# A change to a kernel

A Trainium2 kernel in raw Bass. Each change is traced through the code before it is run; then its result is given, and at the end why.

## The inputs

From the reference program:

~~~python
D_MODEL = 1024
BATCH = 1
SEQ = 512
DEPTH = 2
HEAD_DIM = 64
ROPE_DIMS = HEAD_DIM // 4
ROPE_THETA = 500000.0
Q_BLOCK = 128
CONV_W = 3
CONV_WIDTH = 512
DIFF_HEADS = 4
DIFF_V_DIM = 2 * HEAD_DIM
NSA_HEADS = 8
NSA_GROUPS = 2
NSA_HPG = NSA_HEADS // NSA_GROUPS
CMP_BLOCK = 32
CMP_STRIDE = 16
SEL_BLOCK = 64
SEL_TOPK = 16
N_LOCAL_SEL = 2
WINDOW = 512
PHI_HIDDEN = 128
BRANCH_WIDTH = 512
N_BRANCHES = 3
D_FF = 2816
ALPHA = (2 * DEPTH) ** 0.25
BETA = (8 * DEPTH) ** -0.25
LN_EPS = 1e-5
NEG = -1e30
BIG = 1e30
COL_SIZES = (CONV_WIDTH, CONV_WIDTH, CONV_WIDTH,
             DIFF_HEADS * 2 * HEAD_DIM, DIFF_HEADS * 2 * HEAD_DIM, DIFF_HEADS * DIFF_V_DIM,
             NSA_HEADS * HEAD_DIM, 6 * NSA_GROUPS * HEAD_DIM, N_BRANCHES * NSA_HEADS,
             N_BRANCHES * D_MODEL)
D_IN = sum(COL_SIZES)
SPLIT_POINTS = tuple(int(c) for c in np.cumsum(COL_SIZES)[:-1])
N_MIXERS = 2
N_A_LAYERS = (DEPTH + 1) // 2
N_B_LAYERS = DEPTH // 2
RMS_EPS = 1e-6
def setup_inputs(seed=0):
    out = dict(first_inputs(seed))
    for name, value in second_inputs(seed + 1).items():
        if name != "x":
            out[name + "_2"] = value
    return out
def setup_inputs(seed=0):
    import zlib
    import numpy as np
    out = dict(_drawn_inputs(seed))
    spreads = {}
    factors = {'diff_lambda': 2.957,
     'diff_subln': 6.569,
     'ffn_conv_b': 3.234,
     'a_gate_b_2': 8.0,
     'b_w1_2': 8.0,
     'b_w2_2': 8.0,
     'b_a0_2': 3.055,
     'b_a1_2': 3.023,
     'b_a2_2': 3.154,
     'b_gn_b_2': 8.0,
     'nsa_cmp_pos': 4.416,
     'a_conv_b_2': 3.256,
     'a_b_out_2': 3.48}
    for name, (base, spread) in spreads.items():
        noise = np.random.default_rng([zlib.crc32(name.encode()), seed]).standard_normal(out[name].shape)
        drawn = base * np.exp(spread * noise) if base else spread * noise
        out[name] = __import__('jax').numpy.asarray(drawn.astype(out[name].dtype))
    for name, factor in factors.items():
        out[name] = (out[name] * factor).astype(out[name].dtype)
    return out
~~~

## The kernel

This version passes the check below. Parts that the changes do not touch are left out, as marked.

~~~python
import concourse.bass as bass
from concourse import mybir
from concourse.alu_op_type import AluOpType as ALU
from contextlib import ExitStack
import math
import numpy as np
F32 = mybir.dt.float32
F32R = mybir.dt.float32r
ACT = mybir.ActivationFunctionType
AXX = mybir.AxisListType.X
P = 128
S = 512
# ... lines 13 to 56 left out
for _name, _n in (("ident", P), ("rot", P), ("maskneg", P), ("mean", P), ("cmask", ST * NCMP),
# ... lines 58 to 102 left out
NHR = D // HD
P2COL = {}
_at = 0
for _name, _n in (("ln", 2 * 6 * KT), ("mem_norm", KT), ("conv_w", 4 * KT), ("conv_b", KT), ("b_in", 2 * KT),
                  ("gate_b", 2 * KT), ("lam", KT), ("b_out", KT), ("mu", 6 * KT), ("w0", KT), ("a0", KT), ("k_k", KT),
                  ("k_a", KT), ("r_k", KT), ("gn_g", KT), ("gn_b", KT), ("rms_eps", 1), ("gn_eps", 1)):
    P2COL[_name] = (_at, _n)
    _at += _n
NPAR2 = _at
C2COL = {}
_at = 0
for _name, _n in (("mask1", 2 * P), ("mask2", 2 * P), ("upper", SUB), ("lower", SUB), ("reset", S), ("ones", P), ("sel", 2 * NHR - 2)):
    C2COL[_name] = (_at, _n)
    _at += _n
NCST2 = _at
UNITS = [("diff", qi, hp) for qi in range(ST) for hp in range(DH // 2)] + \
        [(b, qi, w) for b in (0, 1) for qi in range(ST) for w in range(HPG // 2)]
NU = len(UNITS)
HEADS_OF = [2 if kind == "diff" else 4 for kind, _, _ in UNITS]
HEADS_BEFORE = [sum(HEADS_OF[:u]) for u in range(NU + 1)]
NHEADS = HEADS_BEFORE[NU]
U_SEL = DH // 2 * ST
U_CS = U_SEL - ST
NGATE = 3 * KT
Y_N = 12 + KT
assert NU == NGATE
B_BR = B_MERGE + NGATE
def build(nc, a, out, stop=None):
    ctx = ExitStack()
    with ctx:
        def sb(name, shape, dt=F32):
            return ctx.enter_context(nc.sbuf_tensor(name, shape, dt))
        def sem(name):
            return ctx.enter_context(nc.semaphore(name))
        ps = ctx.enter_context(nc.psum_tensor("ps", [P, 8, 512], F32))
        def both(name, shape):
            base = -(-nc.sbuf_base // 32) * 32
            whole = sb(name, shape)
            return whole, nc.alloc_sbuf_tensor_at(name + "_r", shape, F32R, offset=base)
        ARENA = 73
        arena_base = -(-nc.sbuf_base // 32) * 32
        sb("arena", [P, ARENA, S])
        def over(name, first, n, dt=F32):
            return nc.alloc_sbuf_tensor_at(name, [P, n, S], dt, offset=arena_base + first * S * 4)[:]
        ring, RL = both("ring", [P, RING, CHUNK])
        RHF, RH = both("rounded", [P, RING, CHUNK])
        X, XL = over("X", 0, KT), over("X_lo", 0, KT, F32R)
        AH = over("source_hi", 8, KT, F32R)
        XH, XHF = AH, AH.bitcast(F32)
        Z = over("Z", 16, 28)
        PROB, PT = Z[:, 0:8, :], Z[:, 8:12, :]
        Y, YL = over("Y", 44, 12), over("Y_lo", 44, 12, F32R)
        SCR = Y[:, 4:12, :]
        YB = over("YB", 56, ST).rearrange("p t (h d) -> p t h d", h=DH)
        YC = over("YC", 60, ST).rearrange("p t (h d) -> p t h d", h=NH)
        DV = over("DV", 64, ST)
        def tiles(*parts):
            return [t[:, i, :] for t in parts for i in range(t.shape[1])]
        SWAP = over("SWAP", 68, 2)
        NB = NG * NCMP
        BLK = SCR[:, 0:4, :].rearrange("p t s -> p (t s)")[:, 0:2 * 2 * 8 * NB].rearrange("p (a h e b) -> p a h e b", a=2, h=2, e=8)
        HB = SCR[0:NB, 6, 0:2 * P].rearrange("p (a h) -> p a h", a=2)
        YH = tiles(over("Y_hi_a", 28, 4, F32R), over("Y_hi", 16, 8, F32R))
        YLs = tiles(over("Y_lo_a", 44, 4, F32R), over("Y_lo_b", 24, 4, F32R), over("Y_lo_c", 36, 4, F32R))
        RS = sb("RS", [P, S])
        G0 = tiles(over("G0_a", 68, 5), over("G0_b", 53, 3))
        GATES = G0 + tiles(over("G1_a", 64, 4), over("G1_b", 32, 4), over("G2_a", 48, 4), over("G2_b", 40, 2), over("G2_c", 52, 1)) + [RS[:]]
        M, ML = G0, tiles(over("M_lo_a", 68, 5, F32R), over("M_lo_b", 53, 3, F32R))
        MR = tiles(over("M_hi", 56, KT, F32R))
        T1 = over("T1", 60, KT)
        FH, FL, FHR = over("F", 16, FT), over("F_lo", 16, FT, F32R), over("F_hi", 16 + FT, FT, F32R)
        FHRF = FHR.bitcast(F32)
        T = over("T", 8, KT)
        N, NL = over("N", 56, KT), over("N_lo", 56, KT, F32R)
        ZL2 = over("Z_lo", 16, 28, F32R)
        HW, HL = over("H", 16, HALF), over("H_lo", 16, HALF, F32R)
        HR = over("H_hi", 16 + HALF, HALF, F32R)
        HRF = HR.bitcast(F32)
        PART = over("PART", 48, KT)
        MEMT, CST2T, RELU = over("MEM", 64, 4), over("CST2", 68, 4), over("RELU", 68, 4)
# ... lines 183 to 189 stand in the diff
        PAR = sb("PAR", [P, NPAR])
        H = sb("PHI", [P, 2, NG, NCMP])
        KCC = sb("KCC", [P, 32])
        VCC = sb("VCC", [32, NG, HD])
        CS = sb("CS", [P, ST, NH, NCMP])
        CM = sb("CM", [P, 4, ST * NH])
        AM = sb("AM", [P, 2, 4, 4])
        LAM = sb("LAM", [P, 2 * HD + 8])
        MS = sb("MS", [P, 2, ST * DH])
        LE = sb("LE", [P, 2, 2, 2, P + 2])
        def cst(name):
            c, n = CCOL[name]
            return CST[:, c:c + n]
        def par(name, i=0, n=None):
            c, m = PCOL[name]
            return PAR[:, c + i:c + (m if n is None else i + n)]
        landed = [sem(f"landed{j}") for j in range(RING)]
        used = sem("used")
        x_in = [sem(f"x_in{h}") for h in range(2)]
        cst_in = sem("cst_in")
        par_in = sem("par_in")
        x_ready = sem("x_ready")
        out_done = sem("out_done")
        zc = sem("zc")
        tokc = sem("tokc")
        gsig = sem("gsig")
        rot = sem("rot")
        rope = sem("rope")
        cmpin = sem("cmpin")
        cmp_step = sem("cmp_step")
        cs_step = sem("cs_step")
        cs_tr = sem("cs_tr")
        cs_pt = sem("cs_pt")
        cs_av = sem("cs_av")
        cs_out = sem("cs_out")
        lam_step = sem("lam_step")
        at_sc = sem("at_sc")
        at_max = sem("at_max")
        at_exp = sem("at_exp")
        at_comb = sem("at_comb")
        at_tr = sem("at_tr")
        at_pta, at_ptd = sem("at_pta"), sem("at_ptd")
        at_av = sem("at_av")
        at_out = sem("at_out")
        yb_step = sem("yb_step")
        ytr = sem("ytr")
        y_hi, y_lo = sem("y_hi"), sem("y_lo")
        const_r = sem("const_r")
        w_hi, w_lo = sem("w_hi"), sem("w_lo")
        sg = sem("sg")
        kv_swap = sem("kv_swap")
        mg = sem("mg")
        x1pre = sem("x1pre")
        x2pre = sem("x2pre")
        x1 = sem("x1")
        up_a = sem("up_a")
        up_c = sem("up_c")
        up_g = sem("up_g")
        up_h = sem("up_h")
        ln = {k: sem(f"ln_{k}") for k in ("dve", "xc", "qadd", "sums", "act", "y", "hi")}
        LN_DVE, LN_FIRST, LN_SUM, LN_VAR = 3, 1, 2, 3
        LN_SHIFT, LN_MEAN, LN_SQMEAN = 1, 2, 3
        LN_ACT, LN_MCOPY, LN_MSQ, LN_STD = KT + 3, KT + 1, KT + 2, KT + 3
        SQ = [T1[:, 4, :], T1[:, 5, :]]
        QSUM, SHIFT, MEAN = T1[:, 6, :], T1[:, 7, :], T1[:, 7, :]
        JUNK = sb("JUNK", [P, 1])
        PAR2 = sb("PAR2", [P, NPAR2])
        LRU = sb("LRU", [P, 4, KT])
        MID = sb("MID", [P, 3, KT, RC])
        YC_ADD = LE[:].rearrange("p a b c t -> p (a b c t)")[:, 0:HPG * HD]
        MN = MEMT.rearrange("p t n -> p (t n)").rearrange("p (k s) -> p k s", k=KT)
        CST2 = CST2T.rearrange("p t n -> p (t n)")
        MK = Z[:, 8:12, :].rearrange("p k s -> p (k s)").rearrange("p (k s) -> p k s", k=KT)
        MV = Z[:, 12:16, :].rearrange("p k s -> p (k s)").rearrange("p (k n) -> p k n", k=2)
        MNH, MNL = [t.rearrange("p t n -> p (t n)").rearrange("p (k s) -> p k s", k=KT) for t in (MEM_HI, MEM_LO)]
        MNHF = MNH.bitcast(F32)
        MP = T[:, 0:4, :].rearrange("p k s -> p (k s)").rearrange("p (u h s) -> p u h s", u=2, h=MH)
        SPARE = RHF[:].rearrange("p j (e s) -> p (j e) s", e=2)
        VSGF = VSG[:].rearrange("p t n -> p (t n)")
        CSF = CS[:].rearrange("p t h n -> p (t h n)")
# ... lines 270 to 317 left out
        GB = sb("GB", [P, KT])
# ... lines 319 to 356 left out
        def _(sp):
# ... lines 358 to 362 left out
            sp.dma_start(CST[:], a["cst"]).then_inc(cst_in, 16)
# ... lines 364 to 374 left out
        def _(pe):
# ... lines 376 to 382 left out
            def tile(t, k):
                return t[k] if isinstance(t, list) else t[:, k, :]
            def w(j, k):
                return ring[:, j, k * P:k * P + P]
            def wh(j, k):
                return RH[:, j, k * P:k * P + P]
            def wl(j, k):
                return RL[:, j, k * P:k * P + P]
            def first_quad(split, bank, hi, lo, ready, base, step=1, banks_free=None, lanes=RING - 1, before=None, skewed=False):
                def step_of(k, j):
                    pe.wait_ge(ready, base + step * (k + 1))
                    if k == 0:
                        pe.wait_ge(w_lo, split + (j + 1))
                        if banks_free is not None:
                            pe.wait_ge(banks_free[0], banks_free[1] + (j + 1))
                    ins = three(ps[:, bank + j, :], wh(j, k), wl(j, k), tile(hi, k), tile(lo, k), k == 0, k == KT - 1)
                    if k == KT - 1:
                        ins.then_inc(used, 1)
                if skewed:
                    for j in range(2):
                        for k in range(2):
                            step_of(k, j)
                    for j in range(2):
                        step_of(2, j)
                    for k in range(3):
                        step_of(k, 2)
                for k in range(3 if skewed else 0, KT):
                    if before is not None and k == before[0]:
                        before[1]()
                    for j in range(lanes):
                        step_of(k, j)
                for j in range(lanes, RING):
                    if banks_free is not None:
                        pe.wait_ge(banks_free[0], banks_free[1] + (j + 1))
                    product(split + j, j, bank + j, hi, lo)
            def product(split, j, bank, hi, lo, mid=None):
                pe.wait_ge(w_lo, split + 1)
                for k in range(KT):
                    if mid is not None and k == KT - 2:
                        mid()
                    ins = three(ps[:, bank, :], wh(j, k), wl(j, k), tile(hi, k), tile(lo, k), k == 0, k == KT - 1)
                ins.then_inc(used, 1)
            def tokens(split, j, part, n):
                pe.wait_ge(w_lo, split + 1)
                for t in range(ST):
                    for e in range(2):
                        k, c = 2 * part + e, slice(t * P, t * P + P)
                        ins = three(ps[:, t, 0:n], XH[:, k, c], XL[:, k, c], RH[:, j, e * 512:e * 512 + n],
                                    RL[:, j, e * 512:e * 512 + n], k == 0, k == KT - 1)
                ins.then_inc(used, 1)
            def shift(l, i):
                pe.wait_ge(ln["dve"], (l * 2 + i) * 3 + LN_FIRST)
                mm(ps[:, 4, :], cst("mean"), X[:, 0, :], start=True, stop=True).then_inc(ln["sums"], 1)
            def sums(l, i):
                at = l * 2 + i
                pe.wait_ge(ln["dve"], at * LN_DVE + LN_SUM)
                mm(ps[:, 4, :], cst("mean"), RS[:], start=True, stop=False)
                pe.wait_ge(ln["qadd"], at * (KT - 3) + KT - 3)
                mm(ps[:, 5, :], cst("mean"), QSUM, start=True, stop=False)
            def sums_of(l, i, n):
                at, last = l * 2 + i, n == KT - 1
                pe.wait_ge(ln["xc"], at * KT + n + 1)
                ins = mm(ps[:, 4, :], cst("mean"), X[:, n, :], start=False, stop=last)
                if last:
                    ins.then_inc(ln["sums"], 1)
                pe.wait_ge(ln["act"], at * LN_ACT + n + 1)
                ins = mm(ps[:, 5, :], cst("mean"), SQ[n % 2], start=False, stop=last)
                if last:
                    ins.then_inc(ln["sums"], 1)
            def scores(l, u):
                kind, qi, which = UNITS[u]
                W = (qi + 1) * P
                if u > 0:
                    pe.wait_ge(at_exp, l * NU + u)
                for m in ((0, 1, 2, 3) if kind == "diff" else (0, 2, 1, 3)):
                    if kind == "diff":
                        h, o = 2 * which + m // 2, (m % 2) * HD
                        q, k = Z[o:o + HD, Z_DQ + h, qi * P:W], Z[o:o + HD, Z_DK + h, 0:W]
                    else:
                        o, r = (m // 2) * HD, 2 * which + m % 2
# ... lines 463 to 469 stand in the diff
                t = HEADS_BEFORE[u] + i
                if i == 0:
                    if kind == "diff":
                        pe.wait_ge(at_comb, l * (NU // 3) + u + 1)
                    else:
                        pe.wait_ge(at_exp, l * NU + u + 1)
                if i >= 2:
                    pe.wait_ge(at_pta, l * 2 * NU + 2 * u + i - 1)
                elif U_CS <= u < U_SEL:
                    pe.wait_ge(cs_pt, l * ST + u - U_CS + 1)
                elif u > U_SEL:
                    pe.wait_ge(at_ptd, l * 2 * (NU - U_SEL) + 2 * (u - 1 - U_SEL) + i + 1)
                elif u > 0:
                    pe.wait_ge(at_pta, l * 2 * NU + 2 * (u - 1) + i + 1)
                m = 2 * i if kind == "diff" else i
                for kb in range(qi + 1):
                    ins = nc.tensor.transpose(ps[:, 4 + t % 2, kb * P:kb * P + P],
                                              PROB[:, (u % 2) * 4 + m, kb * P:kb * P + P], cst("ident"))
                ins.then_inc(at_tr, 1)
            def values(l, u, i):
                kind, qi, which = UNITS[u]
                t = HEADS_BEFORE[u] + i
                if i == 0:
                    if u == 0:
                        pe.wait_ge(cs_step, l * 4 + 2)
                    elif U_CS <= u < U_SEL:
                        pe.wait_ge(cs_out, l * ST + u - U_CS + 1)
                    else:
                        pe.wait_ge(at_out, l * NU + u)
                if i < 2:
                    pe.wait_ge(at_pta, l * 2 * NU + 2 * u + i + 1)
                else:
                    pe.wait_ge(at_ptd, l * 2 * (NU - U_SEL) + 2 * (u - U_SEL) + i - 1)
                for kb in range(qi + 1):
                    if kind == "diff":
                        h = 2 * which + i
                        o, v = ps[:, 6, i * P:i * P + P], DV[:, kb, h * P:h * P + P]
                    else:
                        c = kind * P + (i // 2) * HD
                        o, v = ps[:, 6, i * HD:i * HD + HD], VSG[:, kb, c:c + HD]
                    ins = mm(o, PT[:, t % 4, kb * P:kb * P + P], v, start=(kb == 0), stop=(kb == qi))
                ins.then_inc(at_av, 1)
            for l in range(DEPTH):
                Q = l * (CPL // RING)
                W0 = l * SPL
                first_quad(W0, 0, XH, XL, x_ready, l * 16, 2, (zc, l * C_Z), 2 if l == 0 else RING - 1)
                with pe.Fori(1, Z_DQ // RING) as i:
                    for j in range(RING):
                        pe.wait_ge(zc, l * C_Z + i * RING + (j + 1))
                        product(W0 + i * RING + j, j, j, XH, XL)
                def rotate(r0, r1):
                    for r in range(r0, r1):
                        if r >= 4:
                            pe.wait_ge(rope, l * NR + r - 3)
                        mm(ps[:, 4 + r % 4, :], cst("rot"), Z[:, ROPE_TILES[r], :], start=True, stop=True).then_inc(rot, 1)
                pe.wait_ge(cst_in, 16)
                pe.wait_ge(const_r, 1)
                for q in range(Z_DQ // RING, C_Z // RING):
                    for j in range(RING):
                        pe.wait_ge(zc, l * C_Z + q * RING + (j + 1))
                        product(W0 + q * RING + j, j, j, XH, XL)
                    if q > Z_DQ // RING:
                        rotate((q - 1) * RING - Z_DQ, q * RING - Z_DQ)
                pe.wait_ge(zc, l * C_Z + C_Z + 4)
                for j in range(RING):
                    tokens(W0 + (B_VSG + j), j, j, VSG_N)
                rotate(Z_KC - Z_DQ, NR)
                pe.wait_ge(tokc, l * 8 + 4)
                for j in range(2):
                    tokens(W0 + (B_DV + j), j, j, DH * P)
                pe.wait_ge(rope, l * NR + NR)
                pe.wait_ge(cmpin, l + 1)
                for c in range(C_PHI):
                    kv, j = c // 2, (B_PHI + c) % RING
                    arrived(Q + (B_PHI + c) // RING, j)
                    for e in range(8):
                        ins = mm(ps[0:NB, 4 + kv, 0:P], BLK[:, kv, c % 2, e, :], w(j, e),
                                 start=(c % 2 == 0 and e == 0), stop=(c % 2 == 1 and e == 7))
                    ins.then_inc(used, 1)
                tokens(W0 + n_split(B_DV2), 2, 2, DH * P)
                pe.wait_ge(cmp_step, l * 6 + 2)
                tokens(W0 + n_split(B_DV2 + 1), 3, 3, DH * P)
                for kv in range(2):
                    ins = nc.tensor.transpose(ps[:, 6, kv * NB:kv * NB + NB], HB[:, kv, :], cst("ident")[0:NB, 0:NB])
# ... lines 554 to 569 left out
                def turn_cs(u, qi):
                    pe.wait_ge(cs_step, l * 4 + 4)
                    pe.wait_ge(at_pta, l * 2 * NU + 2 * u)
                    for h in range(NH):
                        ins = nc.tensor.transpose(ps[0:NCMP, 4 + h // 4, (h % 4) * P:(h % 4) * P + P], CS[:, qi, h, :], cst("ident"))
# ... lines 575 to 601 left out
                for c in range(4):
                    for t in range(ST):
                        ins = nc.tensor.transpose(ps[:, c, t * P:t * P + P], YB[:, t, c, :], cst("ident"))
# ... lines 605 to 607 left out
                for c in range(4):
                    for t in range(ST):
                        ins = nc.tensor.transpose(ps[:, 4 + c, t * P:t * P + P],
                                                  YC[:, t, 2 * c:2 * c + 2, :].rearrange("p h d -> p (h d)"), cst("ident"))
# ... lines 612 to 660 left out
            def rms_out(i):
                pe.wait_ge(out_add, OUT_AT[i] * (KT - 2) + KT - 2)
                mm(ps[:, 5, :], cst("mean"), QS, start=True, stop=False)
                pe.wait_ge(rms_sq, i * KT + KT)
                mm(ps[:, 5, :], cst("mean"), SQ2[(KT - 1) % 2], start=False, stop=True).then_inc(rms_var, 1)
            def mem_squares():
                pe.wait_ge(scaled, 4 + KT)
                pe.wait_ge(mem_y, 1)
                mm(ps[:, 5, 0:S2], cst("mean"), MSUM, start=True, stop=True)
                for t in range(2):
                    ins = mm(ps[:, 5, S2 + t:S2 + t + 1], MSUM[:, t * P:t * P + P], cst("mean")[:, 0:1], start=True, stop=True)
# ... lines 672 to 677 left out
            def gemm(first, tiles, hi, lo, free, base, src, bank=0, event=None, before=None, skewed=False, second=None, third=None):
# ... lines 679 to 684 left out
                if event is not None:
                    other = (bank + RING) % 8
                    for j in range(RING):
                        if j == 1:
                            pe.wait_ge(in_add, IN_AT[event] + 1)
                            mm(ps[:, other + 3, :], cst("mean"), SQX[:, 0, :], start=True, stop=True).then_inc(rms_var, 1)
# ... lines 691 to 706 left out
            def tail(l):
# ... lines 708 to 735 left out
                def turned2(qi):
                    pe.wait_ge(m_p, l * ST + qi + 1)
                    for kb in range(2):
                        if 1 <= qi < ST - 1:
                            pe.wait_ge(m_pt, l * 2 * ST + 2 * (qi - 1) + kb + 1)
                        for h in range(MH):
                            ins = nc.tensor.transpose(ps[:, MEM_TURNED[qi] + kb, h * P:h * P + P],
                                                      MP[:, qi % 2, h, kb * P:kb * P + P], cst("ident"))
# ... lines 744 to 806 left out
            for c in range(C_MK):
                if c == 4:
                    for n in range(KT):
                        pe.wait_ge(rms_sq, 7 * KT + n + 1)
                        ins = mm(ps[:, 0, :], cst("mean"), SQX[:, n, :], start=(n == 0), stop=(n == KT - 1))
# ... lines 812 to 923 left out
            def turn_tokens(u):
# ... lines 925 to 928 left out
                for e, src in enumerate((BH, KH)):
                    for n in range(2):
                        ins = nc.tensor.transpose(ps[:, o, (2 * e + n) * P:(2 * e + n) * P + P], src[:, n0 + n, t], cst("ident"))
                ins.then_inc(rw["tr"], 1)
                for n in range(2):
                    ins = nc.tensor.transpose(ps[:, o + 1, n * P:n * P + P], VH[:, n0 + n, t], cst("ident"))
# ... lines 935 to 943 left out
            def key_grams(u):
# ... lines 945 to 952 left out
                for q in range(QU):
                    ins = nc.tensor.transpose(ps[:, o + 2, q * P:q * P + P], X0[:, q, :], cst("ident"))
# ... lines 955 to 1004 left out
            def turn_output(u):
# ... lines 1006 to 1010 left out
                for n in range(2):
                    nc.tensor.transpose(ps[:, bank, n * P:n * P + P], YTOK[:, 2 * n:2 * n + 2, :].rearrange("p q i -> p (q i)"), cst("ident"))
# ... lines 1013 to 1056 left out
        def _(act):
# ... lines 1058 to 1070 left out
            def squared(l, i, n):
                at = l * 2 + i
                if n == KT - 1:
                    av(JUNK[:], cst("eps"), ACT.Sqrt)
# ... lines 1075 to 1078 left out
            def layer_norm(l, i, bias, following):
# ... lines 1080 to 1084 left out
                av(RS[:], QSUM, ACT.Sqrt, bias=cst("eps")).then_inc(s["act"], 1)
# ... lines 1086 to 1116 left out
            for l in range(DEPTH):
# ... lines 1118 to 1153 left out
                def turned(u):
                    W = (UNITS[u][1] + 1) * P
                    for i in range(2):
# ... lines 1157 to 1160 left out
                        av(PT[:, t % 4, 0:W], ps[:, 4 + t % 2, 0:W], ACT.Copy).then_inc(at_pta, 1)
                def exps(u):
                    W = (UNITS[u][1] + 1) * P
# ... lines 1164 to 1166 left out
                    for m in range(4):
                        ins = av(PROB[:, (u % 2) * 4 + m, 0:W], ps[:, m, 0:W], ACT.Exp, bias=AM[:, u % 2, 1, m:m + 1],
# ... lines 1169 to 1177 left out
                for u in range(NU):
# ... lines 1179 to 1193 left out
                    if u == U_SEL + 5:
                        act.wait_ge(yb_step, l * 4 + 2)
                        av(MS[:, 1, :], MS[:, 0, :], ACT.Sqrt, bias=cst("eps"), scale=1.0 / P).then_inc(yb_step, 1)
# ... lines 1197 to 1658 left out
        def _(dve):
# ... lines 1660 to 1704 left out
                dve.drain()
                for n in range(RING):
                    tt(X[:, n, :], X[:, n, :], SHIFT, ALU.subtract).then_inc(s["xc"], 1)
                def squares(n):
                    dve.wait_ge(s["act"], at * LN_ACT + n + 1)
                    tt(QSUM, SQ[0] if n == 1 else QSUM, SQ[n % 2], ALU.add).then_inc(s["qadd"], 1)
                def ahead_of(n):
                    stt(X[:, n, :], xl[:, n, :], ALPHA, SHIFT, ALU.mult, ALU.subtract)
                    dve.drain()
                    stt(X[:, n, :], XHF[:, n, :], ALPHA, X[:, n, :], ALU.mult, ALU.add)
                dve.drain()
                tt(RS[:], X[:, 0, :], X[:, 1, :], ALU.add)
                squares(1)
                ahead_of(RING)
                for n in (2, 3):
                    dve.drain()
                    tt(RS[:], RS[:], X[:, n, :], ALU.add)
                    squares(n)
                for n in range(RING, KT):
                    dve.drain()
                    dve.wait_ge(used, ready + each * (n + 1))
                    tt(X[:, n, :], X[:, n, :], ps[:, n - RING, :], ALU.add).then_inc(s["xc"], 1)
                    if n + 1 < KT:
                        ahead_of(n + 1)
                    if n < KT - 2:
                        dve.drain()
                        ins = tt(RS[:], RS[:], X[:, n, :], ALU.add)
                        if n == KT - 3:
                            ins.then_inc(s["dve"], 1)
                        squares(n)
            def maxima(l, u):
                W = (UNITS[u][1] + 1) * P
                dve.wait_ge(at_sc, l * NU + u + 1)
                v.tensor_reduce(AM[:, u % 2, 0, :], ps[:, 0:4, 0:W], AXX, ALU.max)
                dve.drain()
                ts(AM[:, u % 2, 1, :], AM[:, u % 2, 0, :], -SCALE, None, ALU.mult).then_inc(at_max, 1)
            def factors(l, u):
                kind, qi, which = UNITS[u]
                W = (qi + 1) * P
                dve.wait_ge(at_exp, l * NU + u + 1)
                v.reciprocal(AM[:, u % 2, 3, :], AM[:, u % 2, 2, :])
                dve.drain()
                if kind == "diff":
                    ts(AM[:, u % 2, 3, 1:4:2], AM[:, u % 2, 3, 1:4:2], LAM[:, 2 * HD + 5:2 * HD + 6], None, ALU.mult)
                    dve.drain()
                    for i in range(2):
                        b = (u % 2) * 4 + 2 * i
                        ts(PROB[:, b + 1, 0:W], PROB[:, b + 1, 0:W], AM[:, u % 2, 3, 2 * i + 1:2 * i + 2], None, ALU.mult)
                    dve.drain()
                    for i in range(2):
                        b = (u % 2) * 4 + 2 * i
                        ins = stt(PROB[:, b, 0:W], PROB[:, b, 0:W], AM[:, u % 2, 3, 2 * i:2 * i + 1], PROB[:, b + 1, 0:W], ALU.mult, ALU.add)
                    ins.then_inc(at_comb, 1)
                else:
                    f = AM[:, u % 2, 3, :].rearrange("p (g r) -> p g r", g=NG)
                    tt(f, f, unit_heads(GSIG[:, qi, 1 + kind, :], which), ALU.mult)
            def unit_heads(t, w):
                return t.rearrange("p (g w r) -> p w g r", g=NG, w=HPG // 2)[:, w]
            def turned(l, u):
                W = (UNITS[u][1] + 1) * P
                for i in range(2, HEADS_OF[u]):
                    t = HEADS_BEFORE[u] + i
                    dve.wait_ge(at_tr, l * NHEADS + t + 1)
                    if t >= 4:
                        dve.wait_ge(at_av, l * NHEADS + t - 3)
                    v.tensor_copy(PT[:, t % 4, 0:W], ps[:, 4 + t % 2, 0:W]).then_inc(at_ptd, 1)
            def outputs(l, u):
                kind, qi, which = UNITS[u]
                dve.wait_ge(at_av, l * NHEADS + HEADS_BEFORE[u + 1])
                if kind == "diff":
                    v.tensor_copy(YB[:, qi, 2 * which:2 * which + 2, :],
                                  ps[:, 6, 0:2 * P].rearrange("p (h d) -> p h d", h=2)).then_inc(at_out, 1)
                else:
                    o = YC_ADD.rearrange("p (h d) -> p h d", h=HPG)
                    tt(o, ps[:, 6, 0:HPG * HD].rearrange("p (h d) -> p h d", h=HPG),
                       AM[:, u % 2, 3, :].unsqueeze(2).to_broadcast([P, HPG, HD]), ALU.mult)
                    dve.drain()
                    y = YC[:, qi].rearrange("p (g w r) d -> p w g (r d)", g=NG, w=HPG // 2)[:, which]
                    tt(y, y, YC_ADD.rearrange("p (g e) -> p g e", g=NG), ALU.add).then_inc(at_out, 1)
            for n in range(KT):
# ... lines 1785 to 1792 stand in the diff
                lam4 = par("lam").rearrange("p (a b d) -> p a b d", a=2, b=2)
                tt(LAM[:, 0:2 * HD].rearrange("p (a d) -> p a d", a=2), lam4[:, :, 0, :], lam4[:, :, 1, :], ALU.mult)
                dve.drain()
                v.tensor_reduce(LAM[:, 2 * HD:2 * HD + 2], LAM[:, 0:2 * HD].rearrange("p (a d) -> p a d", a=2), AXX, ALU.add).then_inc(lam_step, 1)
                ts(LAM[:, 2 * HD + 6:2 * HD + 7], par("subln"), par("lam_keep"), None, ALU.mult)
                dve.wait_ge(zc, l * C_Z + 4 + Z_DQ)
                for c in range(4):
                    tt(SCR[:, 4 + c, :], Z[:, Z_AC + c, :], Z[:, Z_AV + c, :], ALU.mult)
                dve.drain()
                for c in range(4):
                    ts(Y[:, c, :], SCR[:, 4 + c, :], par("conv_a", 8 + c, 1), None, ALU.mult)
                for k in (1, 0):
                    dve.drain()
                    for c in range(4):
                        y = Y[:, c, 2 - k:S]
                        stt(y, SCR[:, 4 + c, 0:S - 2 + k], par("conv_a", 4 * k + c, 1), y, ALU.mult, ALU.add)
                dve.drain()
                for c in range(4):
                    tt(Y[:, c, :], Y[:, c, :], Z[:, Z_AB + c, :], ALU.mult)
                dve.drain()
                for r, t in enumerate(ROPE_TILES):
                    dve.wait_ge(rot, l * NR + r + 1)
                    tt(SCR[:, 4 + r % 2, :], ps[:, 4 + r % 4, :], cst("sin"), ALU.mult)
                    tt(Z[:, t, :], Z[:, t, :], cst("cos"), ALU.mult)
                    dve.drain()
                    tt(Z[:, t, :], Z[:, t, :], SCR[:, 4 + r % 2, :], ALU.add).then_inc(rope, 1)
                dve.wait_ge(kv_swap, l * 32 + 32)
                for kv in range(2):
                    for half in range(2):
                        p0 = PCOL["pos"][0] + kv * CMP_BLOCK + half * CMP_STRIDE
                        for g in range(NG):
                            for odd in range(2):
                                r = slice(odd * HD, odd * HD + HD)
                                src = Z[r, Z_KC + kv, :] if g == odd else SWAP[r, kv, :]
                                src = src.rearrange("p (n e two) -> p n e two", e=8, two=2)[:, half:half + NCMP, :, odd]
                                pos = PAR[r, p0 + odd:p0 + CMP_STRIDE:2].unsqueeze(1).to_broadcast([HD, NCMP, 8])
                                ins = tt(BLK[r, kv, half, :, g * NCMP:g * NCMP + NCMP].rearrange("p e n -> p n e"), src, pos, ALU.add)
                ins.then_inc(cmpin, 1)
                dve.wait_ge(cmp_step, l * 6 + 3)
                v.tensor_copy(H[:], ps[:, 6, 0:2 * NB].rearrange("p (a g n) -> p a g n", a=2, g=NG)).then_inc(cmp_step, 1)
                dve.wait_ge(cmp_step, l * 6 + 5)
                for g in range(NG):
                    o = g * HD
                    v.tensor_copy(KCC[o:o + HD, 0:NCMP], ps[o:o + HD, 4, g * 32:g * 32 + NCMP])
                v.tensor_copy(VCC[0:NCMP, :, :], ps[0:NCMP, 5, 0:NG * HD].rearrange("p (g d) -> p g d", g=NG)).then_inc(cmp_step, 1)
                dve.wait_ge(lam_step, l * 2 + 2)
                tt(LAM[:, 2 * HD + 4:2 * HD + 5], LAM[:, 2 * HD + 3:2 * HD + 4], LAM[:, 2 * HD + 2:2 * HD + 3], ALU.subtract)
                dve.drain()
                tt(LAM[:, 2 * HD + 5:2 * HD + 6], LAM[:, 2 * HD + 4:2 * HD + 5], par("lam_init"), ALU.subtract)
                maxima(l, 0)
                dve.wait_ge(cs_step, l * 4 + 1)
                cm = cst("cmask").rearrange("p (t n) -> p t n", t=ST)
                cv = cst("cvalid").rearrange("p (t n) -> p t n", t=ST)
                for qi in range(ST):
                    for g in range(NG):
                        tt(CS[:, qi, g * HPG:g * HPG + HPG, :],
                           ps[:, 6 + g, qi * P:qi * P + P].rearrange("p (h n) -> p h n", h=HPG)[:, :, 0:NCMP],
                           cm[:, qi].unsqueeze(1).to_broadcast([P, HPG, NCMP]), ALU.add)
                dve.drain()
                csf = CS[:].rearrange("p t h n -> p (t h) n")
                v.tensor_reduce(CM[:, 0, :], csf, AXX, ALU.max)
                dve.drain()
                tt(csf, csf, CM[:, 0, :].unsqueeze(2).to_broadcast([P, ST * NH, NCMP]), ALU.subtract).then_inc(cs_step, 1)
                def compressed_sums():
                    dve.wait_ge(cs_step, l * 4 + 3)
                    v.tensor_reduce(CM[:, 1, :], csf, AXX, ALU.add)
                    dve.drain()
                    for qi in range(ST):
                        ins = tt(CS[:, qi], CS[:, qi], cv[:, qi].unsqueeze(1).to_broadcast([P, NH, NCMP]), ALU.mult)
                    ins.then_inc(cs_step, 1)
                    v.reciprocal(CM[:, 2, :], CM[:, 1, :])
                    dve.drain()
                    dve.wait_ge(gsig, l + 1)
                    c2, c3 = [CM[:, i, :].rearrange("p (t h) -> p t h", t=ST) for i in (2, 3)]
                    tt(c3, c2, GSIG[:, :, 0, :], ALU.mult)
                def compressed_output(qi):
                    dve.wait_ge(cs_av, l * ST + qi + 1)
                    tt(YC[:, qi], ps[:, 6, :].rearrange("p (h d) -> p h d", h=NH),
                       CM[:, 3, qi * NH:qi * NH + NH].unsqueeze(2).to_broadcast([P, NH, HD]), ALU.mult).then_inc(cs_out, 1)
                compressed_sums()
# ... lines 1873 to 2148 left out
            def heads_channels():
                own = cst("ident")[0:NHR, 0:NHR].unsqueeze(2).to_broadcast([NHR, NHR, HD])
# ... lines 2151 to 2326 left out
        def _(pool):
# ... lines 2328 to 2348 left out
            nc.gpsimd.tensor_copy(ZI, cst("ident").unsqueeze(1).to_broadcast([P, QU, P]))
# ... lines 2350 to 2456 left out
def constants():
# ... lines 2458 to 2472 left out
    part = {
        "ident": np.eye(P, dtype=f), "rot": rot, "maskneg": np.where(k[None, :] > k[:, None], f(NEG), f(0)),
# ... lines 2475 to 2478 left out
def kernel(**inputs):
# ... lines 2480 to 2483 left out
    arrays = {
# ... lines 2485 to 2487 left out
        "cst": constants(), "par2": second_params(i), "cst2": second_constants(),
# ... lines 2489 to 2496 left out
~~~

## The check

Each version is built for the chip and then run in the instruction-level simulator with its race detector on. The run must end, and the outputs must be finite and agree with the reference within bounds. A version can fail by a data race, a semaphore race, a deadlock, NaN or inf, wrong values, a read of memory that it has not written, or a refusal by the build. The simulator fills memory that was never written with NaN and refuses most reads of bytes that still belong to an earlier tile. The race detector takes semaphore waits and drains, with what follows from them, as order. Queue order serves between TensorE's matmuls and transposes, except in the row-tile case below; on another engine it does not order a compute instruction's write after an earlier compute instruction's read, whatever the distance. It also counts as data races, when nothing orders them, two engines on one PSUM bank and 32-partition quadrant, reads included; two matmuls from different row tiles of one tiling mode into one bank and quadrant; and two Pool instructions in which different Q7 cores both read or both write the same 16 partitions, the cores being counted from each operand's start partition. A wait on an engine's compute instruction covers its earlier compute instructions. Most reads of SBUF or PSUM bytes last written under another tensor's name are refused, padding included.

## Change 1, to the kernel above

~~~diff
--- before.py
+++ after.py
@@ -183,7 +183,7 @@
         MEM_HI, MEM_LO = over("MEM_hi", 40, 4, F32R), over("MEM_lo", 52, 4, F32R)
         VSG = sb("VSG", [P, ST, VSG_N])
         const_base = -(-nc.sbuf_base // 32) * 32
-        CONST_R = sb("CONST_R", [P, 2 * P], F32R)
+        MASK = sb("MASK", [P, 4 * P], mybir.dt.bfloat16)
         SOLVE_TMP = nc.alloc_sbuf_tensor_at("SOLVE_TMP", [P, 2 * P], F32, offset=const_base)
         GSIG = sb("GSIG", [P, ST, 3, NH])
         CST = sb("CST", [P, NCST])
@@ -463,7 +463,7 @@
                         q, k = Z[o:o + HD, Z_NQ + r, qi * P:W], Z[o:o + HD, Z_KS + kind, 0:W]
                     mm(ps[:, m, 0:W], q, k, start=True, stop=False)
                 for m in range(4):
-                    ins = mm(ps[:, m, qi * P:W], CONST_R[:, 0:P], CONST_R[:, P:2 * P], start=False, stop=True)
+                    ins = mm(ps[:, m, qi * P:W], MASK[:, 0:P], MASK[:, P:2 * P], start=False, stop=True)
                 ins.then_inc(at_sc, 1)
             def turn(l, u, i):
                 kind, qi, which = UNITS[u]
@@ -1785,8 +1785,8 @@
                 dve.wait_ge(src_hi, n + 1)
                 remainder(XL[:, n, :], X[:, n, :], XHF[:, n, :], x_ready, 2)
             dve.wait_ge(cst_in, 16)
-            v.tensor_copy(CONST_R[:, 0:P], cst("ident"))
-            v.tensor_copy(CONST_R[:, P:2 * P], cst("maskneg")).then_inc(const_r, 1)
+            v.tensor_copy(MASK[:, 0:P], cst("ident"))
+            v.tensor_copy(MASK[:, P:2 * P], cst("maskneg")).then_inc(const_r, 1)
             for l in range(DEPTH):
                 C = l * CPL
                 dve.wait_ge(par_in, l * 16 + 16)
~~~

### Trace

1. The diff, in order.
 - Hunk 1: `CONST_R` ([P, 2*P], F32R) becomes `MASK` ([P, 4*P], bfloat16), placed right after `const_base`; `SOLVE_TMP` stays at `offset=const_base`.
 - Hunk 2: the second matmul of each score bank (`ps[:, m, qi * P:W]`, m = 0..3) reads `MASK[:, 0:P]` and `MASK[:, P:2 * P]`.
 - Hunk 3: the two DVE copies of `ident` and `maskneg` write `MASK`; the second still increments `const_r`.

2. Does the layout move? `CONST_R` took 2 * 128 * 4 = 1024 bytes per partition. `MASK` takes 4 * 128 * 2 = 1024 bytes. `GSIG`, `CST` and everything later keep their addresses, and total SBUF use does not change. `SOLVE_TMP` is 2 * 128 * 4 = 1024 bytes from the same rounded base, so it covers `MASK` exactly and reaches no neighbour.

3. Who writes the bytes read? The copies write elements 0..127 (bytes 0..255) and 128..255 (bytes 256..511). The matmuls read elements 0..127 and 128..255, under the name `MASK`. Elements 256..511 are never written, and no printed line reads them. A NaN there would matter only to a reader of `MASK[:, 2*P:]`, and none is printed.

4. Is the write ordered before the first read? DVE waits `cst_in` at 16, copies ident, then copies maskneg with `.then_inc(const_r, 1)`. PE does `pe.wait_ge(const_r, 1)` inside the layer loop, ahead of the products from `Z_DQ` onward and so ahead of `scores(l, 0)`. A wait on the second copy covers the first. The count is 1 from a single increment, as before. The two copies touch disjoint bytes and need no drain between them.

5. Does `SOLVE_TMP` now race or read foreign bytes? Its users are left out. Mask bytes shrink from 0..1023 to 0..511, a subset of what `CONST_R` occupied, with the same PE readers and the same DVE writers at the same places. Every ordering edge on those bytes is therefore unchanged. Bytes 512..1023 lose an earlier writer, but any read through `SOLVE_TMP` already needed its own write under its own name.

6. Are the new operands legal? Both matmul operands are bf16 in SBUF, K = 128 partitions, 128 stationary columns, 128 moving columns. The output is an fp32 PSUM slice. For `qi` = 0 it is columns 0..127; for `qi` = 1 it is 128..255; for `qi` = 3 it is 384..511, always 128 wide and inside one 2 KiB bank. The offsets 0 and 256 bytes are multiples of the element size. The DVE copies cast fp32 to bf16 in SBUF, with nothing accumulated in low precision.

7. Can one PSUM group mix fp32 and bf16 inputs? The q·k matmul uses fp32 `Z` with `start=True`; the mask matmul follows with `start=False, stop=True`. The Trainium skill's PSUM page states that accumulation is driven by `has_written` bits and added in fp32, independent of input type. At `qi` = 1 the first matmul sets bits on columns 0..255, and the mask adds on 128..255. At `qi` = 0 it adds on all 128. The group already mixed fp32 with F32R. The definition of `mm` is left out, but it already takes F32 and F32R operands.

8. Row tiles: the q·k matmuls contract 64 partitions from start 0 or 64, with one matmul per bank m. The mask matmul contracts all 128 partitions, as the F32R one did. The tile geometry and PE issue order are unchanged, so no new pair from different row tiles of one mode arises.

9. Are the values kept? Ident holds 0 and 1, exact in bf16. `maskneg` holds 0 and `NEG` = -1e30; bf16 has fp32's exponent range, so this rounds within about 0.4 % and stays finite. Each output is 1 * value plus 127 products with 0, all zero because every operand is finite. Allowed entries receive exactly 0, so q·k stays fp32 and is untouched. Masked entries are near -1e30; after `-SCALE` times the maximum is applied, Exp gives 0. The diagonal is never masked (`k > k'` is strict), so each row maximum is a real score and the sum is positive. Neither an overflow nor a visible rounding change follows.

10. Remaining names: the three places printed in the diff rename every shown use of `CONST_R`. `CST2`'s "mask1" and "mask2" are dictionary keys, not tensors, so they do not collide with "MASK".

11. Forecast: no fault stands. The riskiest new access is the bf16 read of `MASK` accumulating onto fp32 scores. It is closed by `.then_inc(const_r, 1)` with `pe.wait_ge(const_r, 1)`, and by the values being 0, 1 and a finite -1e30. The version should pass.

Verdict before the run: it passes the check (chance of passing: 93 in 100).

### Result

The version passed the check. It also gave the right result on a Trainium2 chip.

## Why change 1 passed

A near version read memory that it had not written, or went out of bounds:

~~~text
RuntimeError: Attempt to read data for sbuf tensor CST (id: 58) accessed memory that's potentially conflicting with
  - SOLVE_TMP_93 (line 187, 
~~~

From that version to this one:

~~~diff
--- before.py
+++ after.py
@@ -184,5 +184,5 @@
         VSG = sb("VSG", [P, ST, VSG_N])
         const_base = -(-nc.sbuf_base // 32) * 32
-        MASK = sb("MASK", [P, 2 * P], mybir.dt.bfloat16)
+        MASK = sb("MASK", [P, 4 * P], mybir.dt.bfloat16)
         SOLVE_TMP = nc.alloc_sbuf_tensor_at("SOLVE_TMP", [P, 2 * P], F32, offset=const_base)
         GSIG = sb("GSIG", [P, ST, 3, NH])
~~~

The place most easily broken is the size of the new buffer, because `SOLVE_TMP` is laid over it with `alloc_sbuf_tensor_at(..., offset=const_base)`. `SOLVE_TMP` is `[P, 2 * P]` in F32: 256 * 4 = 1024 bytes per partition. `MASK` as `[P, 4 * P]` in bfloat16 is 512 * 2 = 1024 bytes, so the alias ends where `MASK` ends and `GSIG` and `CST` start behind it.

The near version reserved `[P, 2 * P]` in bfloat16, 512 bytes, while the alias kept 1024. Its upper 512 bytes then lay over what is allocated next. By the printed shapes, `GSIG` takes 4 * 3 * 8 * 4 = 384 bytes, so the alias likely ran 128 bytes into `CST`, padding aside. The message names exactly that pair: a read of `CST` conflicting with `SOLVE_TMP_93`. The rule, from the check's text and the message, is that most reads of bytes last written under another tensor's name are refused.

The other risks close in the code: both copies precede `.then_inc(const_r, 1)`, PE waits `const_r` at 1 before `scores`, 0 and 1 are exact in bfloat16, and -1e30 stays finite and huge. The chip run was also right.

The trace in hindsight. Step 2 decided it: it recounted 1024 bytes for `MASK` and for `SOLVE_TMP` and found that the alias reaches no neighbour. The final step named the bf16 accumulation as the riskiest access, but the near version shows that the size in step 2 was the closer edge.

Step 9 holds: its `k > k'` is shorthand for the strict `k[None, :] > k[:, None]`, which leaves the diagonal at 0. Step 7 credits the PSUM page with too much: the page ties accumulation to the `has_written` bits and gives fp32 as the matmul output, but does not say that this is independent of the input type.

Steps 5 and 7 rested partly on left-out lines, the users of `SOLVE_TMP` and the body of `mm`; the result settles both doubts, mixed fp32 and bfloat16 inputs in one group included.

To carry over. When a buffer that serves as the base of a fixed-offset alias changes dtype, recount its bytes per partition against the alias, since the elements in use may need less room than the alias covers.
